# A change to a kernel

A Trainium2 kernel in raw Bass. Each change is traced through the code before it is run; then its result is given, and at the end why.

## The inputs

From the reference program:

~~~python
D_MODEL = 1024
BATCH = 1
SEQ = 256
DEPTH = 1
SB_WIDTH = D_MODEL // 2
SB_HEAD_DIM = 64
SB_HEADS = SB_WIDTH // SB_HEAD_DIM
SB_BLOCK = 128
HGRN_WIDTH = D_MODEL // 2
HGRN_HEAD_DIM = 128
HGRN_HEADS = HGRN_WIDTH // HGRN_HEAD_DIM
HGRN_CHUNK = 64
N_EXPERTS = 32
TOP_K = 4
D_FF = D_MODEL
SWIGLU_ALPHA = 1.702
SWIGLU_LIMIT = 7.0
EXPERT_BLOCK = 128
DEEPNORM_ALPHA = (2 * DEPTH) ** 0.25
DEEPNORM_BETA = (8 * DEPTH) ** -0.25
LN_EPS = 1e-5
RMS_EPS = 1e-6
IN_SPLITS = (SB_WIDTH, SB_WIDTH, SB_WIDTH, HGRN_WIDTH, HGRN_WIDTH, HGRN_WIDTH, HGRN_WIDTH, D_MODEL, D_MODEL)
IN_WIDTH = sum(IN_SPLITS)
D_CONV = D_MODEL
CONV_A_WIDTH = 3
EXPAND = 2
D_INNER = EXPAND * D_MODEL
HEAD_DIM = 64
N_HEADS = D_INNER // HEAD_DIM
N_GROUPS = 4
D_STATE = 128
SSD_CONV_WIDTH = 4
CHUNK = 128
D_XBC = D_INNER + 2 * N_GROUPS * D_STATE
D_FF_2 = 2816
FFN_CONV_WIDTH = 3
N_IN = 2 * D_MODEL + 3 * D_CONV + D_INNER + D_XBC + N_HEADS
EPS = 1e-5
DT_MIN = 1e-3
DT_MAX = 1e-1
def setup_inputs(seed=0):
    out = dict(first_inputs(seed))
    for name, value in second_inputs(seed + 1).items():
        if name != "x":
            out[name + "_2"] = value
    return out
def setup_inputs(seed=0):
    import zlib
    import numpy as np
    out = dict(_drawn_inputs(seed))
    spreads = {}
    factors = {'hgrn_lb_logits': 8.0,
     'hgrn_norm_g': 4.742,
     'router_b': 4.801,
     'expert_b_up': 8.0,
     'expert_b_down': 8.0,
     'ssd_conv_b_2': 4.252,
     'd_skip_2': 8.0,
     'ssd_norm_w_2': 5.812,
     'norm_ffn_w_2': 4.445,
     'ffn_conv_b_2': 6.36,
     'final_norm_w_2': 2.781}
    for name, (base, spread) in spreads.items():
        noise = np.random.default_rng([zlib.crc32(name.encode()), seed]).standard_normal(out[name].shape)
        drawn = base * np.exp(spread * noise) if base else spread * noise
        out[name] = __import__('jax').numpy.asarray(drawn.astype(out[name].dtype))
    for name, factor in factors.items():
        out[name] = (out[name] * factor).astype(out[name].dtype)
    return out
~~~

## The kernel

This version passes the check below. Parts that the changes do not touch are left out, as marked.

~~~python
from collections import namedtuple
from contextlib import ExitStack
import numpy as np
import concourse.bass as bass
from concourse import mybir
from concourse.alu_op_type import AluOpType as ALU
FP32 = mybir.dt.float32
F32R = mybir.dt.float32r
INT32 = mybir.dt.int32
ACT = mybir.ActivationFunctionType
LOG_EXP = "natural_log_exp_and_others"
AX = mybir.AxisListType
P = 128
T = 256
# ... lines 15 to 57 left out
class Count:
    def __init__(self, eng, sem):
        self.eng, self.sem, self.n = eng, sem, 0
    def add(self, ins):
        ins.then_inc(self.sem, 1)
        self.n += 1
        return self.n
    def wait(self, n=None):
        self.eng.wait_ge(self.sem, self.n if n is None else n)
class Stream:
# ... lines 68 to 84 left out
    def lo(self, dve, q, s, size):
        dve.wait_ge(self.hi_done, 3 * q + s + 1)
        dve.tensor_tensor(self.w_lo[:, s, 0:size], self.s.raw[:, s, 0:size],
                          self.w_hi[:, s, 0:size].bitcast(FP32), ALU.subtract).then_inc(self.lo_done, 1)
# ... lines 89 to 91 left out
class FrontStream:
# ... lines 93 to 112 left out
    def lo(self, dve, n):
        dve.wait_ge(self.hi_done, n + 1)
        dve.tensor_tensor(self.low(n), self.raw(n), self.w_hi[:, n % RING, :].bitcast(FP32), ALU.subtract).then_inc(self.lo_done, 1)
# ... lines 116 to 123 left out
def features_out(pe, bank, w, x, j, kt, first=True, last=True, wait_k=None):
    shared = not (first and last)
    for t in range(2):
        for k in range(kt):
            c = slice((2 * j + t) * P, (2 * j + t + 1) * P)
# ... lines 129 to 133 left out
def rows_out(pe, banks, w, kt, x_of, first, last, tile_done, unit_done, shared=False, wait_tile=None):
    for t in range(TT):
        c = slice(t * P, (t + 1) * P)
# ... lines 137 to 144 left out
def rows_out_pair(pe, banks, parts, tile_done, unit_dones):
    for t in range(TT):
        c = slice(t * P, (t + 1) * P)
# ... lines 148 to 157 left out
class LayerNorm:
    def __init__(self, dve, own, h, stats, mv, var_ready, rstd_ready, g, b, h_ready):
        self.dve, self.own, self.h, self.stats, self.mv = dve, own, h, stats, mv
        self.var_ready, self.rstd_ready, self.g, self.b, self.h_ready = var_ready, rstd_ready, g, b, h_ready
    def moments(self, t):
        self.own.wait()
        self.dve.bn_aggr(self.mv[:, t, 0:2], self.stats[:, t, :, :].rearrange("p a c -> p (a c)")).then_inc(self.var_ready, 1)
    def centre(self, t, sources, centred=None):
        self.dve.wait_ge(self.var_ready, t + 1)
        n = D // len(sources)
        for c, x in enumerate(sources):
            ins = self.dve.scalar_tensor_tensor(out=self.h[:, t, n * c:n * c + n], in0=x, scalar=self.mv[:, t, 0:1],
                                                in1=self.g[:, n * c:n * c + n], op0=ALU.subtract, op1=ALU.mult)
# ... lines 171 to 174 left out
    def scale(self, t):
        self.own.wait()
# ... lines 177 to 179 left out
def inverse_root(act, own, dst, tmp, src, scale, bias, signal):
    own.add(act.activation(tmp, src, ACT.Ln, scale=scale, bias=bias))
    own.wait()
    act.activation(dst, tmp, ACT.Exp, scale=-0.5).then_inc(signal, 1)
def mixer1(nc, A, s, out_dbg=None):
    with ExitStack() as ctx:
# ... lines 186 to 188 left out
        def sem(name):
            sems.append(nc.alloc_semaphore(name))
            return sems[-1]
# ... lines 192 to 200 left out
        def in_place(region, at, a, n):
            return region[:, at:at + a * n].rearrange("p (a n) -> p a n", a=a)
# ... lines 203 to 358 left out
        def scalar(act):
# ... lines 360 to 368 left out
            def evac(n, dst, func, scale=1.0):
                act.wait_ge(st.gemm_done, gemms_after[n])
                act.activation(dst, s.bank[n % 2][:, :], func, scale=scale).then_inc(evacuated[n % 2], 1)
# ... lines 372 to 380 left out
            def softplus_parts(g):
# ... lines 382 to 386 left out
                own.wait()
                own.add(act.activation(spl_flat, spl_flat, ACT.Exp, scale=-1.0))
                own.wait()
                act.activation(spl_flat, spl_flat, ACT.Ln, bias=1.0).then_inc(sp_raw, 1)
            def weights(g):
                act.wait_ge(w_sum, 4 * g + 4)
                act.activation(z_flat, z_flat, ACT.Exp).then_inc(w_exp, 1)
# ... lines 394 to 417 left out
            act.activation(lb[:, 2:4, :], lb[:, 0:2, :], ACT.Exp).then_inc(cols_ready, 1)
# ... lines 419 to 424 left out
            for c in range(2):
                act.wait_ge(st.gemm_done, 9 + c)
                act.activation(pair(hq, c), s.bank[c][:, :], ACT.Tanh, scale=0.5).then_inc(q_tanh, 1)
# ... lines 428 to 432 left out
            for n in range(12, NW):
                j = n - 12
                if j < 8:
                    act.wait_ge(e_args, 2 * (j + 1))
                    act.activation(E, E, ACT.Exp).then_inc(e_ready, 1)
# ... lines 438 to 449 left out
            for c in range(2):
                act.wait_ge(ms_mm, c + 1)
                own.add(act.activation(pair(E4, c), s.bank[2 + c][:, :], ACT.Ln, bias=s.eps_hg))
            own.wait()
            act.activation(E, E, ACT.Exp, scale=-0.5).then_inc(rstd_ready, 1)
            split_hi(act, NW + 3)
            act.wait_ge(o_gated, 1)
            for h in range(4):
                act.activation(hg_hi[:, h, :], Q4[:, h, :], ACT.Copy, scale=half_g[:, h:h + 1]).then_inc(hg_hi_done, 1)
# ... lines 459 to 462 left out
            for c in range(4):
                act.wait_ge(hgr_out, c + 1)
                act.activation(pair(x_hi, c), pair(gates, c), ACT.Copy, scale=0.5).then_inc(merged_hi, 1)
# ... lines 466 to 477 left out
            for t in range(TT):
                act.wait_ge(top_ready, t + 1)
                act.activation(rt[:, t, 0, :], lg[:, t, :], ACT.Exp, bias=cnt[:, t:t + 1]).then_inc(ex_ready, 1)
        def vector(dve):
            own = Count(dve, dve_own)
            step = own.add
            def sync_step(ins):
                own.add(ins)
                own.wait()
# ... lines 487 to 491 left out
            for c in range(4):
                dve.wait_ge(tr_hi, c + 1)
                sl = slice(2 * c, 2 * c + 2)
                dve.tensor_tensor(x_lo[:, sl, :].rearrange("p a t -> p (a t)"), s.bank[2 + c][:, :],
                                  x_hi[:, sl, :].rearrange("p a t -> p (a t)").bitcast(FP32), ALU.subtract).then_inc(tr_free, 1)
            for i in range(2):
                dve.wait_ge((first_hi, st.hi_done)[i], 1)
                dve.tensor_tensor(half_unit(st.low(0), i), half_unit(st.raw(0), i), half_unit(w_hi[:, 0, :], i).bitcast(FP32),
                                  ALU.subtract).then_inc((first_lo, st.lo_done)[i], 1)
# ... lines 501 to 513 left out
            def low(dst, bank, hi, ready, signal):
                dve.wait_ge(ready[0], ready[1])
                dve.tensor_tensor(dst, bank, hi.bitcast(FP32), ALU.subtract).then_inc(signal, 1)
# ... lines 517 to 534 left out
            step(dve.tensor_tensor(lb[:, 0, :], l0, lb[:, 4, :], ALU.subtract))
            own.wait()
            dve.tensor_tensor(lb[:, 1, :], l1, lb[:, 4, :], ALU.subtract).then_inc(cols_ready, 1)
# ... lines 538 to 548 left out
            own.wait()
# ... lines 550 to 560 left out
            for h in range(4):
                for t in range(TT):
                    c = slice(t * P, (t + 1) * P)
                    step(dve.tensor_tensor_scan(hb[:, h, c], C("ones"), hlf[:, h, c], 0.0, op0=ALU.mult, op1=ALU.add))
            own.wait()
# ... lines 566 to 571 left out
            def exponent_args(j):
                if j == 0:
                    last = hb[:, :, P - 1:P].to_broadcast([P, 4, P])
                    dve.tensor_tensor(E4[:, :, 0:P], last, hb[:, :, 0:P], ALU.subtract).then_inc(e_args, 1)
                    dve.tensor_copy(E4[:, :, P:T], hb[:, :, P:T]).then_inc(e_args, 1)
                else:
# ... lines 578 to 580 left out
                    dve.tensor_tensor(e0, ref, b0, ALU.subtract).then_inc(e_args, 1)
                    dve.tensor_tensor(e1, b1, ref, ALU.subtract).then_inc(e_args, 1)
# ... lines 583 to 589 left out
            for j in range(10):
                n = 12 + j
                if j < 8:
                    dve.wait_ge(e_ready, j + 1)
                    own.wait()
# ... lines 595 to 601 left out
                    else:
                        h = HALVES[j - 1]
                        dve.tensor_tensor(Q[:, 0:512].rearrange("p (n h) -> p n h", h=h), halves(q_f, h)[1], halves(E, h)[1], ALU.mult).then_inc(qk_ready, 1)
                        for t in range(TT):
                            c = slice(t * P, (t + 1) * P)
# ... lines 607 to 647 left out
            for h in range(4):
                dve.wait_ge(hg_hi_done, h + 1)
                dve.scalar_tensor_tensor(out=hg_lo[:, h, :], in0=Q4[:, h, :], scalar=half_g[:, h:h + 1],
                                         in1=hg_hi[:, h, :].bitcast(FP32), op0=ALU.mult, op1=ALU.subtract).then_inc(hg_done, 1)
# ... lines 652 to 655 left out
            for c in range(4):
# ... lines 657 to 661 left out
                dve.scalar_tensor_tensor(out=pair(x_lo, c), in0=pair(gates, c), scalar=0.5, in1=pair(x_hi, c).bitcast(FP32),
                                         op0=ALU.mult, op1=ALU.subtract).then_inc(merged_done, 1)
# ... lines 664 to 682 left out
            def scaled_rows(t):
                dve.wait_ge(centred, t + 1)
                dve.wait_ge(ht_mm, 2 * t + 2)
                norm.scale(t)
            def top_mask(t):
# ... lines 688 to 697 left out
                own.wait()
                step(dve.tensor_tensor_scan(rank, C("ones")[:, 0:N_EXPERTS], eq, 0.0, op0=ALU.mult, op1=ALU.add))
                step(dve.tensor_reduce(cnt[:, 2 + t:3 + t], rt[:, t, 5, :], AX.X, ALU.add))
                own.wait()
                step(dve.tensor_tensor(rank, rank, eq, ALU.mult))
                step(dve.tensor_scalar(cnt[:, 4 + t:5 + t], cnt[:, 2 + t:3 + t], -1.0, float(TOP_K), op0=ALU.mult, op1=ALU.add))
                own.wait()
# ... lines 705 to 731 left out
            own.wait()
# ... lines 733 to 735 left out
            own.wait()
            step(dve.reciprocal(cnt[:, 8:10], cnt[:, 6:8]))
            step(dve.tensor_tensor(cnt[:, 15:16], cnt[:, 14:15], cnt[:, 13:14], ALU.add))
            own.wait()
# ... lines 740 to 748 left out
            own.wait()
        def tensor(pe):
# ... lines 751 to 774 left out
            def z_products(g):
                pe.wait_ge(evacuated[0], 2)
                pe.wait_ge(evacuated[1], 2)
                for hh in range(4):
                    h = 4 * g + hh
                    r = slice(64 * (h % 2), 64 * (h % 2) + 64)
                    if g:
                        pe.wait_ge(w_sum, hh + 1)
                    pe.matmul(s.bank[2 + hh][:, 0:256], lhsT=k_t[r, h // 2, 0:P], rhs=q_t[r, h // 2, :], start=True, stop=True)
                    pe.matmul(s.bank[2 + hh][:, 256:384], lhsT=k_t[r, h // 2, P:T], rhs=q_t[r, h // 2, P:T], start=True, stop=True).then_inc(z_mm, 1)
            def tri_products(g):
# ... lines 786 to 790 left out
                for hh in range(4):
                    bank = s.bank[2 + hh]
                    pe.matmul(bank[:, 0:128], lhsT=C("neg_tri"), rhs=spl[:, hh, 0, :], start=True, stop=True)
                    pe.matmul(bank[:, 128:256], lhsT=C("neg_tri"), rhs=spl[:, hh, 1, :], start=True, stop=False)
                    pe.matmul(bank[:, 128:256], lhsT=C("neg_ones"), rhs=spl[:, hh, 2, :], start=False, stop=True)
                    pe.matmul(bank[:, 256:384], lhsT=C("neg_tri"), rhs=spl[:, hh, 2, :], start=True, stop=True).then_inc(tri_mm, 1)
            def pv(g):
# ... lines 798 to 802 left out
                for hh in range(4):
                    h = 4 * g + hh
                    r, c = slice(64 * (h % 2), 64 * (h % 2) + 64), T * (hh // 2)
                    v = v_tok[:, :, 64 * h:64 * h + 64]
                    w = z[:, hh, :, :].rearrange("p b t -> p (b t)")
# ... lines 808 to 810 left out
            def first_gemm():
                hi, lo = st.w(0, KD, COLS)
                for t in range(TT):
                    c, out = slice(t * P, t * P + P), s.bank[0][:, T * t:T * t + T]
# ... lines 815 to 853 left out
            def level(j):
# ... lines 855 to 864 left out
                else:
# ... lines 866 to 869 left out
                    for h in range(4):
                        out = slice(P * h, P * h + P)
# ... lines 872 to 977 left out
def experts(nc, A, s):
    UNITS = EXPERT_UNITS
    DVE_STEPS = 5 + 2 * 2
    with ExitStack() as ctx:
# ... lines 982 to 984 left out
        def sem(name):
            sems.append(nc.alloc_semaphore(name))
            return sems[-1]
# ... lines 988 to 1019 left out
        rows = (slice(0, SLOTS), slice(SLOTS, P))
# ... lines 1021 to 1078 left out
        def act_step(act, i, last=False):
# ... lines 1080 to 1083 left out
            for b in range(2):
                act.wait_ge(glu_ready, i * 2 + b + 1)
                act.activation(tanh[:, b, :, :], pre[:, b, :, 0, :], ACT.Tanh, scale=0.851).then_inc(tanh_ready, 1)
# ... lines 1087 to 1098 left out
            act.activation(y_rows[:, :], U[0][:, :], ACT.Copy, scale=0.5).then_inc(y_out, 1)
# ... lines 1100 to 1116 left out
        def vector_steps(dve, steps):
# ... lines 1118 to 1142 left out
            def step(i, last=False):
# ... lines 1144 to 1146 left out
                for b in range(2):
                    both = pre[:, b, :, :, :]
                    dve.wait_ge(turned, i * 2 + b + 1)
                    dve.tensor_tensor(both.rearrange("p g k n -> p (g k) n").rearrange("p a (h n) -> p a h n", h=2),
# ... lines 1151 to 1178 left out
        def vector(dve):
# ... lines 1180 to 1188 left out
            for t in range(TT):
                norm.centre(t, [s.bank[ACC + 2 * t + c][:, :] for c in range(2)])
                norm.scale(t)
# ... lines 1192 to 1324 left out
                pe.wait_ge(scaled_ready, i + 1)
                pe.wait_ge(bank_t_read, i * 2 + 2)
                turn_scatter()
                if not last:
                    turn_gather(i + 1)
                for b in range(2):
                    unit_loaded(q, j + 4 + b, place[4 + b], after)
                    pe.wait_ge(act_ready, i * 2 + b + 1)
                    down_part(j + 4 + b, place[4 + b], b, after, last)
            if first:
                pe.wait_ge(s.first_onehot, 2)
                pe.wait_ge(s.first_h_ready, 2)
                first_gather(0)
                first_gather(1)
                for r in range(ROUND):
                    step(0, r)
            else:
                n = n_steps(pe)
                early, last = early_round(pe), last_round(pe)
                with pe.Fori(1, early) as q:
                    for r in range(ROUND):
                        step(q, r)
                for r in range(ROUND):
                    step(early, r, False, 1)
                for r in range(ROUND):
                    step(last, r, r == ROUND - 1, 2)
                pe.wait_ge(y_out, n + 1)
                pe.wait_ge(scatter_out, n)
                for t in range(TT):
                    scatter_rows(t).then_inc(scattered, 1)
        def first_tensor(pe):
            tensor_steps(pe, True)
        def tensor(pe):
            tensor_steps(pe, False)
        return Programs(first_sync, first_gpsimd, first_scalar, first_vector, first_tensor), Programs(sync, gpsimd, scalar, vector, tensor)
def mixer2(nc, A, s):
    XBC_TAPS, A_TAPS, N_HEADS, N_GROUPS, ROWS = 4, 3, 32, 4, 14
    with ExitStack() as ctx:
        def sb(name, shape, dt=FP32):
            return ctx.enter_context(nc.sbuf_tensor(name, shape, dt))
        sems = []
        def sem(name):
            sems.append(nc.alloc_semaphore(name))
            return sems[-1]
        u_hi, u_lo = sb("u_hi", [P, KD, T], F32R), sb("u_lo", [P, KD, T], F32R)
        ya_hi, ya_lo = sb("ya_hi", [P, KD, T], F32R), sb("ya_lo", [P, KD, T], F32R)
        bcv = sb("b_c_v", [P, 24, T])
        xbc = sb("x_b_c", [P, 24, T])
        with nc.sbuf_tensor("w_dt_hi", [P, KD, N_HEADS], F32R) as w_dt_hi, nc.sbuf_tensor("w_dt_lo", [P, KD, N_HEADS], F32R) as w_dt_lo:
            pass
        zt = sb("z", [P, 16, T])
        dt_heads = zt[0:N_HEADS, 8, :]
        gates = sb("gates_2", [P, 16, T])
        x_tok = bcv[:, 8:24, :].rearrange("p a t -> p (a t)").rearrange("p (t f) -> p t f", t=TT)
        decay = bcv[:, 0:6, :].rearrange("p a t -> p (a t)").rearrange("p (r h b) -> p r h b", r=2, h=2)
        squares = [bcv[:, 6:8, :].rearrange("p a t -> p (a t)"), sb("squares", [P, 2 * T])[:, :]]
        cbm = xbc[:, 16:22, :].rearrange("p a t -> p (a t)").rearrange("p (g n) -> p g n", g=4)
        mv = sb("rms_mv", [P, TT, 3])
        w_dt, dt_bias, a_col = sb("w_dt", [P, KD, N_HEADS]), sb("dt_bias", [P, N_HEADS]), sb("a_log", [P, N_HEADS])
        dt, loga = sb("dt", [P, TT, N_HEADS]), sb("log_a", [P, TT, N_HEADS])
        dt_tmp = sb("dt_tmp", [P, TT, N_HEADS])
        shift = sb("decay_shift", [P, 3, N_HEADS])
        acum = sb("acum", [N_HEADS, T])
        sums = sb("decay_sums", [P, ROWS, T])
        rstd = sb("group_rstd", [P, T])
        half_w = sb("half_norm_w", [P, 16])
        C = lambda name: s.con[:, SHARED.index(name), :]
        diag = rstd
        diag = diag[:, :].rearrange("p (t c) -> p t c", t=TT)
        squares_of_h = zt[:, 4:8, :].rearrange("p a t -> p (a t)")
        st = s.back
        evac_sem = [sem(f"m3_evac{i}") for i in range(4)]
        (par_loaded, half_ready, r_ready, diag_ready, ut_mm, ut_hi, ut_lo, dt_mm, dt_raw, dt_ready, acum_mm,
         shift_ready, act_own, dve_own, pool_own) = (sem("m3_" + n) for n in (
            "par_loaded", "half_ready", "r_ready", "diag_ready", "ut_mm", "ut_hi", "ut_lo", "dt_mm", "dt_raw", "dt_ready",
            "acum_mm", "shift_ready", "act_own", "dve_own", "pool_own"))
        tap_done, xbc_ready, cv_ready, conv_a, ya_ready, ya_hi_done, ya_done = (sem("m3_" + n) for n in (
            "tap_done", "xbc_ready", "cv_ready", "conv_a", "ya_ready", "ya_hi_done", "ya_done"))
        (cb_mm, cbm_ready, xt_mm, xtok_ready, row_mm, decay_ready, m_ready, y_mm, y_ready, z_tanh, gated, squared,
         ms_mm, rstd_ready, normed, y_hi, y_done) = (sem("m3_" + n) for n in (
# ... lines 1405 to 1411 stand in the diff
        merged, merged_hi, merged_done, out_first, h_done = (sem("m3_" + n) for n in (
            "merged", "merged_hi", "merged_done", "out_first", "h_done"))
        s.h_done = h_done
        cols = [2048 + COLS * c for c in range(12)] + [7168 + COLS * c for c in range(12)] + [COLS * c for c in range(4)]
        W_IN = {n: c for n, c in zip(range(28), cols)}
        W_IN.update({32 + c: 5120 + COLS * c for c in range(8)})
        W_IN.update({40 + c: 1024 + COLS * c for c in range(4)})
        S_OUT = [(c, kh) for kh in range(2) for c in range(4)]
        O_OUT = [(c, kh) for c in range(2) for kh in range(2)]
        N_UNITS = 56
        bank_seq = [(n, n % 3) for n in range(44)]
        bank_seq += [(48 + c, c) for c in range(4)]
        bank_of, use_of = {}, {}
        seen = [0, 0, 0, 0]
        for n, b in bank_seq:
            bank_of[n], use_of[n] = b, seen[b]
            seen[b] += 1
        for n in range(44, 48):
            bank_of[n], use_of[n] = bank_of[n + 4], use_of[n + 4]
        def split_hi(act, n):
            st.hi(act, n // 3, n % 3, KD * COLS, n - 2 if n >= 3 else None)
        def split_lo(dve, n):
            st.lo(dve, n // 3, n % 3, KD * COLS)
        def pair(t, c):
            return t[:, 2 * c:2 * c + 2, :].rearrange("p a t -> p (a t)")
        def load_step_widths(sp):
            sp.dma_start(w_dt[:, :, :], A["w_in_2"][0].rearrange("(k p) n -> p k n", p=P)[:, :, 10240:10272]).then_inc(par_loaded, 16)
            sp.dma_start(dt_bias[:, :], A["dt_bias_2"][0].partition_broadcast(P)).then_inc(par_loaded, 16)
            sp.dma_start(a_col[:, :], A["a_log_2"][0].partition_broadcast(P)).then_inc(par_loaded, 16)
        s.load_step_widths = load_step_widths
        def sync(sp):
            w_in = A["w_in_2"][0].rearrange("(k p) n -> p k n", p=P)
            def unit(n):
                if n in W_IN:
                    return w_in[:, :, W_IN[n]:W_IN[n] + COLS]
                if n < 32:
                    return A["w_a_out_2"][0].rearrange("(k p) n -> p k n", p=P)[:, :, COLS * (n - 28):COLS * (n - 27)]
                if n < 52:
                    cb, kh = S_OUT[n - 44]
                    return A["w_s_out_2"][0].rearrange("(a k p) n -> a p k n", p=P, k=KD)[kh, :, :, COLS * cb:COLS * cb + COLS]
                c, kh = O_OUT[n - 52]
                return A["w_o_2"][0].rearrange("(k p) n -> p k n", p=P)[:, 4 * kh:4 * kh + 4, 512 * c:512 * c + 512]
            for n in range(3, 52):
                st.load(sp, n // 3, n % 3, unit(n), KD, COLS)
            for n in range(52, N_UNITS):
                st.load(sp, n // 3, n % 3, unit(n), 4, 512)
        def gpsimd(pool):
            pool.wait_ge(evac_sem[2], 4)
            pool.wait_ge(evac_sem[1], 4)
            pool.wait_ge(evac_sem[0], 4)
            for j in range(4):
                c = pair(bcv, 4 + j)
                pool.tensor_tensor(c, c, pair(bcv, 8 + j), ALU.mult).then_inc(cv_ready, 1)
            for j in range(4):
# ... lines 1466 to 1484 stand in the diff
            act.wait_ge(par_loaded, 48)
            act.activation(w_dt_hi[:, :, :], w_dt[:, :, :], ACT.Copy).then_inc(w_dt_split, 1)
            for t in range(TT):
                act.wait_ge(s.h_ready, t + 1)
                own.add(act.activation(squares_of_h, s.h[:, t, :], ACT.Square, accum_out=mv[:, t, 0:1]))
                own.wait()
                inverse_root(act, own, mv[:, t, 2:3], mv[:, t, 1:2], mv[:, t, 0:1], 1.0 / D, s.eps_ln, r_ready)
                act.wait_ge(r_ready, t + 1)
                act.activation(diag[:, t, :], C("identity"), ACT.Copy, scale=mv[:, t, 2:3]).then_inc(diag_ready, 1)
            for k in range(KD):
                act.wait_ge(ut_mm, k // 2 + 1)
                act.activation(u_hi[:, k, :], s.bank[3 + k // 2][:, T * (k % 2):T * (k % 2) + T], ACT.Copy, scale=s.col("norm_mix_w_2", k)).then_inc(ut_hi, 1)
            split_hi(act, 2)
            act.wait_ge(dt_heads_mm, 1)
            act.activation(dt_heads, s.bank[7][0:N_HEADS, P:P + T], ACT.Copy).then_inc(dt_copied, 1)
            act.preload_act_table_set(LOG_EXP)
            act.wait_ge(dt_raw, 1)
            own.add(act.activation(dt_tmp[:, :, :], dt[:, :, :], ACT.Abs))
            own.wait()
            own.add(act.activation(dt_tmp[:, :, :], dt_tmp[:, :, :], ACT.Exp, scale=-1.0))
            act.wait_ge(par_loaded, 48)
            own.add(act.activation(a_col[:, :], a_col[:, :], ACT.Exp))
            own.wait()
            act.activation(dt_tmp[:, :, :], dt_tmp[:, :, :], ACT.Ln, bias=1.0).then_inc(dt_raw, 1)
            def evac(n, dst, func, scale=1.0, signal=None):
                act.wait_ge(st.gemm_done, n + 1)
                act.activation(dst, s.bank[bank_of[n]][:, :], func, scale=scale).then_inc(signal or evac_sem[bank_of[n]], 1)
            for n in range(12):
                evac(n, pair(bcv, n), ACT.Copy)
                split_hi(act, n + 3)
            def ya_part(j):
                act.wait_ge(ya_ready, j + 1)
                act.activation(pair(ya_hi, j), pair(bcv, j), ACT.Copy).then_inc(ya_hi_done, 1)
            for n in range(12, 24):
                m = n - 12
                act.wait_ge(st.gemm_done, n + 1)
                for t in range(2):
                    act.activation(xbc[:, 2 * m + t, :], s.bank[n % 3][:, T * t:T * t + T], ACT.Identity,
                                   scale=s.col("ssd_conv_w_2", 24 * 3 + 2 * m + t), bias=s.col("ssd_conv_b_2", 2 * m + t)).then_inc(tap_done, 1)
                split_hi(act, n + 3)
                act.wait_ge(evac_sem[n % 3], use_of[n] + 1)
                act.activation(pair(xbc, m), pair(xbc, m), ACT.Silu).then_inc(xbc_ready, 1)
                if m % 3 == 2:
                    ya_part(m // 3)
            def load_sums(p):
# ... lines 1530 to 1546 stand in the diff
                act.wait_ge(gated, g + 1)
                for c in range(2):
                    act.activation(squares[c], pair(xbc, 2 * g + c), ACT.Square, scale=0.5).then_inc(squared, 1)
            def group_rstd(g):
                act.preload_act_table_set(LOG_EXP)
                act.wait_ge(ms_mm, g + 1)
                if g:
                    act.wait_ge(normed, g)
                own.add(act.activation(rstd[:, :], s.bank[7][:, 0:T], ACT.Ln, bias=s.eps_ln))
                own.wait()
                act.activation(rstd[:, :], rstd[:, :], ACT.Exp, scale=-0.5).then_inc(rstd_ready, 1)
            def group_hi(g):
                act.wait_ge(normed, g + 1)
                if g == 2:
                    act.wait_ge(st.gemm_done, 44)
                dst = ya_hi if g < 2 else u_hi
                for i in range(4):
                    act.activation(dst[:, 4 * (g % 2) + i, :], xbc[:, 4 * g + i, :], ACT.Copy,
                                   scale=half_w[:, 4 * g + i:4 * g + i + 1]).then_inc(y_hi, 1)
            for n in range(24, 44):
                if n == 28:
                    decays(0)
                if 28 <= n < 43:
                    decays(n - 27)
                if n < 28:
                    evac(n, pair(gates, n - 24), ACT.Tanh, 0.5)
                elif n < 32:
                    act.wait_ge(st.gemm_done, n + 1)
                elif n < 40:
                    evac(n, pair(zt, n - 32), ACT.Tanh, 0.5, z_tanh)
                else:
                    evac(n, pair(gates, n - 36), ACT.Tanh, 0.5)
                split_hi(act, n + 3)
                if n == 24:
                    act.wait_ge(acum_mm, 1)
                    for b, scale in ((0, 1.0), (1, -1.0), (2, 1.0)):
                        own.add(act.activation(shift[:, b, :], s.bank[7][:, 32 * b:32 * b + 32], ACT.Copy, scale=scale))
                    own.wait()
                    act.activation(acum[:, :], s.bank[7][0:N_HEADS, P:P + T], ACT.Copy).then_inc(shift_ready, 1)
                    act.wait_ge(shift_ready, 1)
                    act.dma_start(sums_dram, acum[:, :]).then_inc(sums_stored, 16)
                if n == 25:
                    act.wait_ge(sums_stored, 16)
                    for p in range(ROWS // 2):
                        load_sums(p)
                for g, at in ((0, 34), (1, 37), (2, 41)):
                    if n == at:
                        group_squares(g)
                    if n == at + 1:
                        group_rstd(g)
                    if n == at + 2 and g < 2:
                        group_hi(g)
            group_squares(3)
            group_hi(2)
            split_hi(act, 47)
            group_rstd(3)
            group_hi(3)
            for n in range(45, 55):
                if n < 51:
                    split_hi(act, n + 3)
                if 48 <= n < 52:
                    act.wait_ge(merged, n - 47)
                    act.activation(pair(ya_hi, n - 48), pair(gates, n - 44), ACT.Copy, scale=0.5).then_inc(merged_hi, 1)
                if 51 <= n < 54:
                    split_hi(act, n + 3)
        def vector(dve):
            own = Count(dve, dve_own)
            step = own.add
            split_lo(dve, 0)
            step(dve.tensor_scalar(half_w[:, :], s.colrange("ssd_norm_w_2", 0, 16), 0.5, None, op0=ALU.mult))
            dve.wait_ge(w_dt_split, 1)
            dve.tensor_tensor(w_dt_lo[:, :, :], w_dt[:, :, :], w_dt_hi[:, :, :].bitcast(FP32), ALU.subtract).then_inc(w_dt_split, 1)
            for k in range(KD):
                dve.wait_ge(ut_hi, 2 * (k // 2) + 2)
                dve.scalar_tensor_tensor(out=u_lo[:, k, :], in0=s.bank[3 + k // 2][:, T * (k % 2):T * (k % 2) + T], scalar=s.col("norm_mix_w_2", k),
                                         in1=u_hi[:, k, :].bitcast(FP32), op0=ALU.mult, op1=ALU.subtract).then_inc(ut_lo, 1)
            for n in range(1, 3):
                split_lo(dve, n)
            dve.wait_ge(dt_mm, 1)
            dve.wait_ge(par_loaded, 48)
            dve.tensor_tensor(dt[:, :, :], s.bank[7][:, 0:64].rearrange("p (t h) -> p t h", t=TT),
                              dt_bias[:, :].unsqueeze(1).to_broadcast([P, TT, N_HEADS]), ALU.add).then_inc(dt_raw, 1)
# ... lines 1629 to 1631 left out
            dve.scalar_tensor_tensor(out=loga[:, :, :], in0=dt[:, :, :], scalar=-1.0, in1=a_col[:, :].unsqueeze(1).to_broadcast([P, TT, N_HEADS]),
# ... lines 1633 to 1635 left out
            def conv_a_part(j):
                dve.wait_ge(cv_ready, 4)
                for d in range(A_TAPS):
# ... lines 1639 to 1649 left out
                    own.wait()
            def ya_low(j):
                dve.wait_ge(ya_hi_done, j + 1)
                dve.tensor_tensor(pair(ya_lo, j), pair(bcv, j), pair(ya_hi, j).bitcast(FP32), ALU.subtract).then_inc(ya_done, 1)
            for n in range(12, 24):
                m = n - 12
                dve.wait_ge(tap_done, 2 * m + 2)
                for d in range(1, XBC_TAPS):
# ... lines 1658 to 1666 left out
                    own.wait()
# ... lines 1668 to 1679 left out
            def x_tokens(f):
                t, q = f // 4, f % 4
                dve.wait_ge(xt_mm, f + 1)
                dve.tensor_tensor(x_tok[:, t, 512 * q:512 * q + 512].rearrange("p (h d) -> p h d", d=64),
                                  s.bank[3 + f % 4][:, :].rearrange("p (h d) -> p h d", d=64),
                                  dt[:, t, 8 * q:8 * q + 8].unsqueeze(2).to_broadcast([P, 8, 64]), ALU.mult).then_inc(xtok_ready, 1)
            def weigh(p):
                dve.wait_ge(decay_ready, p + 1)
                m = decay[:, p % 2, :, :]
                dve.tensor_tensor(m, m, cbm[:, p // 4, :].unsqueeze(1).to_broadcast([P, 2, 384]), ALU.mult).then_inc(m_ready, 1)
            def y_out(p):
                dve.wait_ge(y_mm, p + 1)
                dve.scalar_tensor_tensor(out=xbc[:, p, :], in0=xbc[:, p, :], scalar=s.cols[:, 0, p:p + 1], in1=s.bank[5 + p % 2][:, 0:T],
                                         op0=ALU.mult, op1=ALU.add).then_inc(y_ready, 1)
            def group_lo(g):
                dst_hi, dst_lo = (ya_hi, ya_lo) if g < 2 else (u_hi, u_lo)
                for i in range(4):
                    dve.wait_ge(y_hi, 4 * g + i + 1)
                    k = 4 * (g % 2) + i
                    dve.scalar_tensor_tensor(out=dst_lo[:, k, :], in0=xbc[:, 4 * g + i, :], scalar=half_w[:, 4 * g + i:4 * g + i + 1],
                                             in1=dst_hi[:, k, :].bitcast(FP32), op0=ALU.mult, op1=ALU.subtract).then_inc(y_done, 1)
            for n in range(24, 44):
# ... lines 1702 to 1723 left out
                for g, at in ((0, 37), (1, 40)):
                    if n == at:
# ... lines 1726 to 1730 left out
            for n in range(45, 52):
                if n >= 48:
# ... lines 1733 to 1739 left out
                    dve.scalar_tensor_tensor(out=pair(ya_lo, cb), in0=g, scalar=0.5, in1=pair(ya_hi, cb).bitcast(FP32),
                                             op0=ALU.mult, op1=ALU.subtract).then_inc(merged_done, 1)
# ... lines 1742 to 1752 left out
        def tensor(pe):
# ... lines 1754 to 1772 left out
            for k in range(KD):
                m = product3(pe, s.bank[7][0:N_HEADS, P:P + T], (w_dt_hi[:, k, :], w_dt_lo[:, k, :]), (u_hi[:, k, :], u_lo[:, k, :]), k == 0, k == KD - 1)
# ... lines 1775 to 1777 left out
            for t in range(TT):
                m = pe.transpose(s.bank[7][:, 32 * t:32 * t + 32], dt_heads[:, P * t:P * t + P], C("identity")[0:N_HEADS, 0:N_HEADS])
# ... lines 1780 to 1784 left out
            def scan_out(p):
# ... lines 1786 to 1788 left out
                for hh in range(2):
                    r, f = slice(64 * hh, 64 * hh + 64), slice(64 * (2 * p + hh), 64 * (2 * p + hh) + 64)
                    bank, w = s.bank[5 + p % 2], decay[:, p % 2, hh, :]
                    pe.matmul(bank[r, 0:T], lhsT=x_tok[:, 0, f], rhs=w[:, 0:T], start=True, stop=False)
                    m = pe.matmul(bank[r, P:T], lhsT=x_tok[:, 1, f], rhs=w[:, T:T + P], start=False, stop=True)
                m.then_inc(y_mm, 1)
            def mean_squares(g):
                if g < N_GROUPS - 1:
                    parts = 2
                    pe.wait_ge(squares_added, g + 1)
                else:
                    parts = 4
                    pe.wait_ge(squared, 2 * g + 2)
                for i in range(parts):
                    m = pe.matmul(s.bank[7][:, 0:T], lhsT=C("mean512"), rhs=squares[i // 2][:, T * (i % 2):T * (i % 2) + T], start=(i == 0), stop=(i == parts - 1))
                m.then_inc(ms_mm, 1)
            for n in range(24, 28):
                unit(n, u)
                if n == 24:
# ... lines 1808 to 1811 left out
                    for t in range(TT):
                        m = pe.matmul(s.bank[7][0:N_HEADS, P + P * t:2 * P + P * t], lhsT=loga[:, t, :], rhs=C("causal"), start=True, stop=True)
                    m.then_inc(acum_mm, 1)
                if n == 25:
                    pe.wait_ge(xbc_ready, 12)
                    for g in range(N_GROUPS):
# ... lines 1818 to 1820 left out
                if n in (26, 27):
                    for f in range(4 * (n - 26), 4 * (n - 26) + 4):
                        pe.wait_ge(cbm_ready, f + 1) if f < 4 else pe.wait_ge(xtok_ready, f - 3)
                        if f == 0:
                            pe.wait_ge(ya_done, 4)
# ... lines 1826 to 1829 left out
            pe.wait_ge(xtok_ready, 5)
            pe.wait_ge(shift_ready, 1)
            for n in range(28, 44):
                if n == 28:
                    pe.wait_ge(xtok_ready, 6)
                unit(n, ya if n < 32 else u)
                for g, at in ((0, 35), (1, 38), (2, 42)):
                    if n == at:
                        mean_squares(g)
                if n == 28:
                    pe.wait_ge(xtok_ready, 8)
                scan_out(n - 28)
            pe.wait_ge(y_done, 8)
            for n in range(44, 48):
                if n == 46:
                    mean_squares(3)
                if n == 47:
                    pe.wait_ge(decay_ready, 16)
# ... lines 1848 to 1865 left out
def ffn(nc, A, s):
    D_FF, TAPS = 2816, 3
    KF = D_FF // P
    UP_UNITS, DOWN_K = 2 * D_FF // COLS, (4, 4, 4, 4, 4, 2)
    N_UNITS = UP_UNITS + 2 * len(DOWN_K)
    with ExitStack() as ctx:
# ... lines 1872 to 1874 left out
        def sem(name):
            sems.append(nc.alloc_semaphore(name))
            return sems[-1]
# ... lines 1878 to 1908 left out
        def square_half(act, own, i, t, c, done):
            act.wait_ge(done, 2 * c + t + 1)
            own.add(act.activation(squares_of_h[i], half(s.h, t, c), ACT.Square, accum_out=mv[:, TT * i + t, c:c + 1]))
            if c == 0:
                own.wait()
                own.add(act.activation(mv[:, TT * i + t, 2:3], mv[:, TT * i + t, 0:1], ACT.Identity, scale=1.0 / D, bias=s.eps_ln))
        def root_of(act, own, i, t):
            own.wait()
# ... lines 1917 to 1940 left out
        def scalar(act):
            own = Count(act, act_own)
            act.preload_act_table_set(LOG_EXP)
            for c in range(2):
                for t in range(TT):
                    square_half(act, own, 0, t, c, s.h_done)
                    if c:
                        root_of(act, own, 0, t)
                        act.activation(diag[:, t, :], C("identity"), ACT.Copy, scale=mv[:, t, 4:5]).then_inc(diag_ready, 1)
                        if t == 0:
                            split_hi(act, 1)
            for k in range(KD):
                act.wait_ge(vt_mm, k // 2 + 1)
                act.activation(v_hi[:, k, :], s.bank[3 + k // 2][:, T * (k % 2):T * (k % 2) + T], ACT.Copy, scale=s.col("norm_ffn_w_2", k)).then_inc(vt_hi, 1)
            split_hi(act, 2)
            for n in range(UP_UNITS):
                act.wait_ge(st.gemm_done, BASE + n + 1)
                if n < UP_UNITS // 2:
                    for t in range(2):
                        f = 2 * n + t
                        act.activation(h1[:, f, :], s.bank[n % 3][:, T * t:T * t + T], ACT.Identity,
                                       scale=s.col("ffn_conv_w_2", KF * (TAPS - 1) + f), bias=s.col("ffn_conv_b_2", f)).then_inc(tap_done, 1)
# ... lines 1963 to 1973 left out
            for c in range(2):
                for t in range(TT):
                    square_half(act, own, 1, t, c, summed)
                    if c:
                        root_of(act, own, 1, t)
                        act.wait_ge(weighted, 2 * c + t + 1)
                        if t == 0:
                            act.activation(result[:, 0, :], result[:, 0, :], ACT.Copy, scale=mv[:, TT, 4:5]).then_inc(out_ready, 1)
                        else:
                            act.activation(half(result, 1, 1), half(result, 1, 1), ACT.Copy, scale=mv[:, TT + 1, 4:5]).then_inc(out_ready, 1)
        def vector(dve):
            own = Count(dve, dve_own)
            for k in range(KD):
                dve.wait_ge(vt_hi, 2 * (k // 2) + 2)
                dve.scalar_tensor_tensor(out=v_lo[:, k, :], in0=s.bank[3 + k // 2][:, T * (k % 2):T * (k % 2) + T], scalar=s.col("norm_ffn_w_2", k),
                                         in1=v_hi[:, k, :].bitcast(FP32), op0=ALU.mult, op1=ALU.subtract).then_inc(vt_lo, 1)
            split_lo(dve, 2)
            for n in range(UP_UNITS):
                if n < UP_UNITS // 2:
                    dve.wait_ge(tap_done, 2 * n + 2)
                    for d in range(1, TAPS):
# ... lines 1995 to 2003 left out
                        own.wait()
                else:
# ... lines 2006 to 2014 left out
                    dve.tensor_tensor(pair(p_lo, c), pr, pair(p_hi, c).bitcast(FP32), ALU.subtract).then_inc(evac_sem[n % 3], 1)
# ... lines 2016 to 2217 left out
~~~

## The check

Each version is built for the chip and then run in the instruction-level simulator with its race detector on. The run must end, and the outputs must be finite and agree with the reference within bounds. A version can fail by a data race, a semaphore race, a deadlock, NaN or inf, wrong values, a read of memory that it has not written, or a refusal by the build. The simulator fills memory that was never written with NaN and refuses most reads of bytes that still belong to an earlier tile. The race detector takes semaphore waits and drains, with what follows from them, as order. Queue order serves between TensorE's matmuls and transposes, except in the row-tile case below; on another engine it does not order a compute instruction's write after an earlier compute instruction's read, whatever the distance. It also counts as data races, when nothing orders them, two engines on one PSUM bank and 32-partition quadrant, reads included; two matmuls from different row tiles of one tiling mode into one bank and quadrant; and two Pool instructions in which different Q7 cores both read or both write the same 16 partitions, the cores being counted from each operand's start partition. A wait on an engine's compute instruction covers its earlier compute instructions. Most reads of SBUF or PSUM bytes last written under another tensor's name are refused, padding included.

## Change 1, to the kernel above

~~~diff
--- before.py
+++ after.py
@@ -1405,7 +1405,7 @@
             "cb_mm", "cbm_ready", "xt_mm", "xtok_ready", "row_mm", "decay_ready", "m_ready", "y_mm", "y_ready", "z_tanh",
             "gated", "squared", "ms_mm", "rstd_ready", "normed", "y_hi", "y_done"))
         w_dt_split, dt_heads_mm, dt_copied = sem("m3_w_dt_split"), sem("m3_dt_heads_mm"), sem("m3_dt_copied")
-        squares_added = sem("m3_squares_added")
+        squares_added, args_ready = sem("m3_squares_added"), sem("m3_args_ready")
         sums_stored = sem("m3_sums_stored")
         sums_dram = nc.dram_tensor("decay_sums_dram", (N_HEADS, T), FP32, kind="Internal").ap()
         sums_loaded = [sem(f"m3_sums_loaded{r}") for r in range(ROWS // 2)]
@@ -1466,19 +1466,45 @@
                 pool.wait_ge(conv_a, j + 1)
                 pool.wait_ge(cv_ready, 4)
                 pool.tensor_tensor(pair(bcv, j), pair(bcv, j), pair(bcv, 8 + j), ALU.mult).then_inc(ya_ready, 1)
-            for g in range(N_GROUPS):
+            def decay_args(p):
+                pool.wait_ge(shift_ready, 1)
+                pool.wait_ge(sums_loaded[p % (ROWS // 2)], 16 * (p // (ROWS // 2) + 1))
+                if p >= 2:
+                    pool.wait_ge(y_mm, p - 1)
+                else:
+                    pool.wait_ge(xtok_ready, 1)
+                    pool.wait_ge(ya_done, 4)
+                for hh in range(2):
+                    h, row = 2 * p + hh, sums[:, (2 * p + hh) % ROWS, :]
+                    for b, c in ((0, slice(0, P)), (1, slice(P, T)), (2, slice(P, T))):
+                        pool.tensor_scalar(decay[:, p % 2, hh, P * b:P * b + P], row[:, c], shift[:, b, h:h + 1], 0.0,
+                                           op0=ALU.subtract, op1=ALU.min).then_inc(args_ready, 1)
+            def gate_group(g):
                 y = xbc[:, 4 * g:4 * g + 4, :].rearrange("p a t -> p (a t)")
                 pool.wait_ge(y_ready, 4 * g + 4)
                 pool.wait_ge(evac_sem[(33 + 2 * g) % 3], use_of[33 + 2 * g] + 1)
                 pool.wait_ge(evac_sem[(32 + 2 * g) % 3], use_of[32 + 2 * g] + 1)
                 pool.tensor_tensor(y, y, zt[:, 4 * g:4 * g + 4, :].rearrange("p a t -> p (a t)"), ALU.mult).then_inc(gated, 1)
-                if g < N_GROUPS - 1:
-                    pool.wait_ge(squared, 2 * g + 2)
-                    pool.tensor_tensor(squares[0], squares[0], squares[1], ALU.add).then_inc(squares_added, 1)
+            def add_squares(g):
+                pool.wait_ge(squared, 2 * g + 2)
+                pool.tensor_tensor(squares[0], squares[0], squares[1], ALU.add).then_inc(squares_added, 1)
+            def norm_group(g):
                 pool.wait_ge(rstd_ready, g + 1)
                 pool.wait_ge(gated, g + 1)
                 pool.tensor_tensor(xbc[:, 4 * g:4 * g + 4, :], xbc[:, 4 * g:4 * g + 4, :],
                                    rstd[:, :].unsqueeze(1).to_broadcast([P, 4, T]), ALU.mult).then_inc(normed, 1)
+            for p in range(N_HEADS // 2):
+                decay_args(p)
+                for g, at in ((0, 5), (1, 9), (2, 13)):
+                    if p == at:
+                        gate_group(g)
+                for g, at in ((0, 7), (1, 10), (2, 14)):
+                    if p == at:
+                        add_squares(g)
+                    if p == at + 1:
+                        norm_group(g)
+            gate_group(3)
+            norm_group(3)
         def scalar(act):
             own = Count(act, act_own)
             split_hi(act, 1)
@@ -1530,17 +1556,9 @@
                 r = 2 * p % ROWS
                 act.dma_start(sums[:, r:r + 2, :], sums_dram[2 * p:2 * p + 2, :].partition_broadcast(P)).then_inc(sums_loaded[p % (ROWS // 2)], 16)
             def decays(p):
-                act.wait_ge(sums_loaded[p % (ROWS // 2)], 16 * (p // (ROWS // 2) + 1))
-                if p >= 2:
-                    act.wait_ge(y_mm, p - 1)
-                for hh in range(2):
-                    h, row = 2 * p + hh, sums[:, (2 * p + hh) % ROWS, :]
-                    for b, c in ((0, slice(0, P)), (1, slice(P, T)), (2, slice(P, T))):
-                        own.add(act.activation(decay[:, p % 2, hh, P * b:P * b + P], row[:, c], ACT.Relu, scale=-1.0,
-                                               bias=shift[:, b, h:h + 1]))
-                own.wait()
+                act.wait_ge(args_ready, 6 * (p + 1))
                 both = decay[:, p % 2, :, :].rearrange("p h b -> p (h b)")
-                act.activation(both, both, ACT.Exp, scale=-1.0).then_inc(decay_ready, 1)
+                act.activation(both, both, ACT.Exp).then_inc(decay_ready, 1)
                 if p + ROWS // 2 < N_HEADS // 2:
                     load_sums(p + ROWS // 2)
             def group_squares(g):
~~~

### Trace

1. The diff, hunk by hunk.
   - Hunk 1 allocates one more semaphore, `args_ready`.
   - Hunk 2, in `gpsimd`, adds `decay_args(p)`. It reads `sums` rows and `shift`, writes `decay` (a view of `bcv[:, 0:6, :]`) and increments `args_ready` six times per p.
   - Hunk 2 also splits the old per-group loop into `gate_group`, `add_squares` and `norm_group`. These are interleaved with `decay_args` over p = 0..15, with g = 3 at the tail.
   - Hunk 3, in `scalar`, replaces the waits and six Relu activations of `decays(p)` by `act.wait_ge(args_ready, 6 * (p + 1))`. The Exp scale changes from -1.0 to the default.

2. Arithmetic. The old form was Relu(-row + shift), then Exp with scale -1, which is exp(-max(shift - row, 0)). The new form is `op0=ALU.subtract, op1=ALU.min` with 0.0, then Exp, which is exp(min(row - shift, 0)). The two are equal. `shift[:, b, h:h + 1]` has the same b and h in both, so the -1.0 used to fill b = 1 enters both in the same way.

3. Operands. The Pool instruction reads `sums` and `shift` and writes `decay`. All three are SBUF, so the rule that GpSimd cannot reach PSUM is not touched. The pointer scalar is a [P, 1] fp32 column and the second scalar is an immediate. Shapes are [P, 128] in and out, legal as printed.

4. Who writes the bytes first? `shift` comes from ACT: three copies, `own.wait()`, then the `acum` copy that increments `shift_ready`. Pool waits `shift_ready` 1, which covers those copies. `sums` rows come from the DMA, and Pool waits 16 for p = 0..6 and 32 for p = 7..13 on each of the seven semaphores, then 48 for p = 14 and 15. `load_sums(p + 7)` is issued by ACT after its `args_ready` wait for p, so Pool has finished reading rows 2p and 2p + 1 before they are replaced. That holds.

5. Reuse of `decay`. For p = 2 the wait is `y_mm` 1, which is `scan_out(0)`, the last reader of slot 0. For p = 15 it is `y_mm` 14, which is `scan_out(13)`, of slot 1. For p = 0 and 1 the slot lies over `bcv` rows 0..5, and the added waits `xtok_ready` 1 and `ya_done` 4 stand before the first write. `ya_done` 4 follows the four `ya_low` reads, each of which follows the matching `ya_hi` copy.

   ACT's in-place Exp comes after six Pool completions. `args_ready` has one incrementing engine, and 6(p + 1) is exactly the count after p. No counting fault appears here.

6. Now the interleaving, because Pool executes its waits in program order and ACT does too. ACT's loop for n = 24..43 runs `decays(0)` at n = 28. For 28 <= n < 43 it runs `decays(n - 27)` before the evacuation of unit n:
   - n = 28: `decays(0)`, `decays(1)`
   - n = 31: `decays(4)`
   - n = 32: `decays(5)`, then `evac(32, pair(zt, 0), ACT.Tanh, 0.5, z_tanh)`
   - n = 33: `decays(6)`, then `evac(33, pair(zt, 1), ...)`
   - n = 36: `decays(9)`, then unit 36

7. Pool's order. p = 4: `decay_args(4)`. p = 5: `decay_args(5)`, then, since `(0, 5)` matches, `gate_group(0)`. Only after that does p = 6 run `decay_args(6)`.

   After `decay_args(5)` the value of `args_ready` is 36. `decays(6)` needs 42.

8. What does `gate_group(0)` need? `pool.wait_ge(evac_sem[(33 + 2 * g) % 3], use_of[33 + 2 * g] + 1)` with g = 0 is `evac_sem[0]` against `use_of[33] + 1`. Bank 0 carries units 0, 3, ..., 33, so `use_of[33]` is 11 and the wait is for 12. The other waits are `evac_sem[2]` for unit 32 and `y_ready` 4.

   Question: can the twelfth count arrive before ACT issues its Tanh of unit 33? For n = 32..39 ACT signals `z_tanh` instead of `evac_sem`, so the increment comes from the vector engine, in lines left out. What the printed lines do show is that `gate_group(0)` multiplies by `zt[:, 0:4, :]`, whose rows 2 and 3 are `pair(zt, 1)`, written by ACT at n = 33.

   In the version that passes, the waits in that same block are the only ones at hand that can put this read after that write. The earlier Pool waits concern `cv_ready`, `conv_a` and the `evac_sem` counts of 4. A race-free kernel therefore has one of the three waits depend on ACT's `evac(33)`. Whichever one it is, Pool cannot pass `gate_group(0)` before that Tanh completes.

9. The cycle follows.
   - ACT at n = 33 stands in `decays(6)` at `act.wait_ge(args_ready, 42)`, ahead of `evac(33)`.
   - `args_ready` stays at 36 until Pool runs `decay_args(6)`.
   - Pool stands in `gate_group(0)` until unit 33's Tanh has run and its evacuation has been counted.
   - That Tanh is behind ACT's wait.

   No other instruction increments `args_ready`, and no count on the page lets either side go first. The old code had no such edge, because ACT computed the Relu arguments itself and never waited for Pool inside `decays`. The schedule does not matter: both queues are fixed by program order.

10. Is the same true of the other groups? `gate_group(1)` at p = 9 needs unit 35, evacuated at n = 35 after `decays(8)`. `args_ready` for 8 is already given, so this is free. `gate_group(2)` at p = 13 needs unit 37, after `decays(10)`, also free. Only g = 0 is placed one step too early: with p = 5 it needs a unit that ACT reaches only after `decays(6)`.

11. Remaining places. `add_squares(0)` at p = 7 waits `squared` 2, which `group_squares(0)` gives at n = 34 after `decays(7)`. `decay_args(7)` precedes it, so it would be reachable. `norm_group(0)` at p = 8 waits `rstd_ready` 1, from `group_rstd(0)` at n = 35 after `decays(8)`. `decay_args(8)` precedes `norm_group(0)` in the loop body, so it too would close. Neither is reached.

12. Weighing. The values, the operands and the buffer orders of `decay`, `sums` and `shift` close on printed lines. The one fault is the wait cycle between Pool's `gate_group(0)` and ACT's `decays(6)`. It is met on every schedule, before any output is written, and no race was found ahead of it. The residual doubt is the left-out vector lines that raise `evac_sem[0]`, which the argument in step 8 bounds. The forecast is that the run stops with ACT, Pool and then the other engines waiting for ever.

Verdict before the run: it deadlocks (chance of passing: 4 in 100).

### Result

The version deadlocked.

~~~text
DeadlockException: Deadlock detected!
simulate(): machine quiescent with 18 timeline(s) still parked — deadlock:
  core 0 I-3597: parked on SemWait { wait: SyncWait { sync_type: semaphore, id: 121, ant_name: Some("back_lo_done"), wait_mode: sem_ge_imm, wait_value: Some(37), wait_reg: None }, receive_overhead_ns: 0 }
  core 0 I-3786: parked on SemWait { wait: SyncWait { sync_type: semaphore, id: 123, ant_name: Some("m3_evac0"), wait_mode: sem_ge_imm, wait_value: Some(12), wait_reg: None }, receive_overhead_ns: 8 }
  core 0 I-4282: parked on SemWait { wait: SyncWait { sync_type: semaphore, id: 170, ant_name: Some("m3_args_ready"), wait_mode: sem_ge_imm, wait_value: Some(42), wait_reg: None }, receive_overhead_ns: 8 }
  core 0 I-5202: parked on SemWait { wait: SyncWait { sync_type: semaphore, id: 158, ant_name: Some("m3_z_tanh"), wait_mode: sem_ge_imm, wait_value: Some(2), wait_reg: None }, receive_overhead_ns: 7 }
[cut]
~~~

## Trying a fix

Steps 7 to 9 found this: Pool is parked on `m3_evac0` 12 in `gate_group(0)`, ACT on `m3_args_ready` 42 in `decays(6)`, and `m3_z_tanh` 2 awaits unit 33's Tanh. `decay_args(6)` must precede `gate_group(0)`; moving (0, 5) to (0, 6) supplies that.

~~~diff
--- before.py
+++ after.py
@@ -1496,5 +1496,5 @@
             for p in range(N_HEADS // 2):
                 decay_args(p)
-                for g, at in ((0, 5), (1, 9), (2, 13)):
+                for g, at in ((0, 6), (1, 9), (2, 13)):
                     if p == at:
                         gate_group(g)
~~~

With `decay_args(6)` issued first, `args_ready` reaches 42, so ACT runs unit 33's Tanh and Pool's gate can pass. `add_squares(0)` at p = 7 and `norm_group(0)` at p = 8 still follow the gate and the arguments that ACT needs. The later groups close likewise on printed order. The move changes no buffer or count. The remaining risk is a left-out vector order of `y_out` against `weigh`, or a race hidden by the stop. Chance of passing: 88 in 100.

The patched version passed the check.

The run confirms that issuing `decay_args(6)` before `gate_group(0)` ends the wait cycle, and that no race or second stop lay behind it; the patched version was not run on a chip. The patch cures the fault: all six argument instructions per pair stay on Pool. It gives up only the place of `gate_group(0)` ahead of `decay_args(6)`. Whether ACT's `evac(33)` could instead go before `decays(6)` depends on left-out vector lines.

## Why change 1 failed

The deciding rule comes from the code: each engine meets its waits in program order, so a signal that stands behind a blocked wait cannot help to release it. Before the change, ACT computed the arguments itself, and `decays` waited directly on no semaphore that Pool increments.

A chip would very likely hang too: the Trainium skill's page "Debugging Trainium Hangs" names an unsatisfiable set of semaphore waits as a cause of hangs.

The trace in hindsight. The forecast before the change was run was right, and steps 6 to 9 decided it.

Step 8 rested on left-out vector lines, inferring that one of three waits depends on `evac(33)`. The message shows Pool at the wait on bank 0's evacuation count, which agrees with that inference; the vector increment itself is not printed. Step 10's view that only g = 0 was misplaced agrees with the patched version, which changes that entry alone and passes.

To carry over. When work moves to another in-order engine and is interleaved there with older waits, compare at each slot the last count already signalled with what the waited-for engine needs before it can signal back.
